# A change to a kernel

A Trainium2 kernel in Tile. Each change is traced through the code before it is run; then its result is given, and at the end why.

## The inputs

From the reference program:

~~~python
D_MODEL = 1024
BATCH = 1
SEQ = 1024
DEPTH = 1
DEC_BATCH = 8
DEC_SEQ = 1
PAST_LEN = 512
PAGE_SIZE = 128
D_MIX = D_MODEL
HEAD_DIM = 64
D_NSA = D_MIX // 2
N_HEADS = D_NSA // HEAD_DIM
N_KV = 2
GROUP = N_HEADS // N_KV
D_KV = 2 * N_KV * HEAD_DIM
CMP_BLOCK = 64
N_SELECT = 16
WINDOW = 512
Q_BLOCK = 64
D_POOL = D_MIX // 4
POOL_WINDOWS = (2, 4, 8, 16)
N_POOL_GROUPS = 4
POOL_GROUP_DIM = D_POOL // N_POOL_GROUPS
POOL_MAX = 16
D_GMLP = D_MIX - D_NSA - D_POOL
N_GMLP_GROUPS = 4
GMLP_GROUP_DIM = D_GMLP // N_GMLP_GROUPS
CHUNK = 128
D_IN = 2 * D_NSA + 3 * D_KV + 3 * N_HEADS + 2 * D_POOL + 3 * D_GMLP
EPS = 1e-6
NEG_INF = -1e30
SEL_FORCED = 1e4
SEL_INVALID = -1e4
kernel_name = 'hymba_nsa_pool_gmlp_step'
_first_inputs = setup_inputs
_narrow_inputs = setup_inputs
~~~

The reference program's inputs, by name, type and shape:

~~~text
x_prompt: float32 [1, 1024, 1024]
x_sample: float32 [8, 1, 1024]
cache_kv_cmp: float32 [1, 40, 128, 2, 2, 64]
cache_kv_sel: float32 [1, 40, 128, 2, 2, 64]
cache_kv_win: float32 [1, 8, 512, 2, 2, 64]
state_pool: float32 [1, 8, 15, 256]
page_table: int32 [8, 4]
norm_pre: float32 [1, 1024]
w_in: float32 [1, 1024, 3096]
cmp_pe: float32 [1, 2, 64, 64]
cmp_w1: float32 [1, 2, 64, 64]
cmp_w2: float32 [1, 2, 64, 64]
pool_w: float32 [1, 4, 64, 64]
pool_scale: float32 [1, 256]
gmlp_norm: float32 [1, 256]
gmlp_ws: float32 [1, 4, 128, 128]
gmlp_bs: float32 [1, 4, 128]
w_out: float32 [1, 1024, 1024]
norm_post: float32 [1, 1024]
~~~

## The kernel

This version passes the check below. Parts that the changes do not touch are left out, as marked.

~~~python
from contextlib import ExitStack
from inspect import isgeneratorfunction
import numpy as np
import concourse.bass as bass
import concourse.tile as tile
from concourse import mybir
from concourse._compat import with_exitstack
F32 = mybir.dt.float32
F16 = mybir.dt.float16
I32 = mybir.dt.int32
AF = mybir.ActivationFunctionType
ALU = mybir.AluOpType
AX = mybir.AxisListType
NT = 1032
CH = 344
NEG = -1e30
EPS = 1e-6
SLOTS = [(k, g) for g in range(4) for k in range(2)]
(G_KSK, G_KWK, G_KSV, G_KWV, G_Q, G_KCK, G_KCV, G_ZC0, G_U0, G_ZC1, G_U1,
 G_PIN0, G_ZB0, G_PIN1, G_ZB1, G_V0, G_ZA) = (0, 1, 2, 3, 4, 8, 9, 10, 11, 12, 13, 14, 15, 16, 17, 18, 19)
CP = {}
CT = {}
CE = {}
CD = {}
def _lay(table, items):
    o = 0
    for name, n in items:
        table[name] = (o, n)
        o += n
    return o
NCT = _lay(CT, [("ts", 1024), ("tw", 640)])
NCP = _lay(CP, [("tc", 128), ("mc", 128), ("sl", 8), ("bm", 8),
                ("cnt", 32), ("qsc", 4)])
# ... lines 34 to 40 stand in the diff
    nc = tc.nc
    V, S, G, Y = nc.vector, nc.scalar, nc.gpsimd, nc.sync
    PS = bass.MemoryType.PSUM
    fp = ctx.enter_context(tc.tile_pool(name="fp", bufs=2, space=PS))
    sp = ctx.enter_context(tc.tile_pool(name="sp", bufs=2, space=PS))
    op = ctx.enter_context(tc.tile_pool(name="op", bufs=2, space=PS))
    C = tc.alloc_tile_pool(name="C", bufs=1, side="left")
    W = tc.alloc_tile_pool(name="W", bufs=1, side="left")
    X = tc.alloc_tile_pool(name="X", bufs=1, side="left")
    RW = tc.alloc_tile_pool(name="RW", bufs=1, side="right")
    D = tc.alloc_tile_pool(name="D", bufs=1, side="right")
    ctx.enter_context(tc.manual_schedule())
    def mm(out, l, r, st, en):
        nc.tensor.matmul(out, lhsT=l, rhs=r, start=st, stop=en)
    bg = []
    posts = []
    hold = {}
    def bg_step():
        for g in list(bg):
            try:
                next(g)
            except StopIteration:
                bg.remove(g)
    def run_post(p):
        r = p() if p is not None else None
        if r is not None:
            bg.append(r)
            if not isgeneratorfunction(p):
                return
            try:
                next(r)
            except StopIteration:
                bg.remove(r)
    def flush():
        while posts:
            run_post(posts.pop(0))
    def need(*keys):
        n = 0
        while any(k not in hold for k in keys):
            flush()
            bg_step()
            n += 1
            assert n < 60, keys
    live = [0]
    now = [0.0]
    pool = [0.0]
    def later(us):
        pool[0] = max(pool[0], now[0]) + us
        return pool[0]
    def until(t):
        while now[0] < t:
            yield
    def busy(n=1):
        return "attn" in hold and live[0] + n > 5
    def grab(n=1):
        live[0] += n
    def wait(*keys):
        while any(k not in hold for k in keys):
            yield 0, None
    def settle():
        n = 0
        flush()
        while bg:
            bg_step()
            flush()
            n += 1
            assert n < 60
    def chunk(gen):
        r = next(gen, None)
        if r is None:
            return None
        flush()
        if r[1] is not None:
            posts.append(r[1])
        now[0] += r[0]
        return r[0]
    def drain(gen):
        while chunk(gen) is not None:
            pass
    cpt = C.tile([128, NCP], F32, name="cpt")
# ... lines 121 to 172 left out
        return W.tile(shape or [128, NT], dt, tag="t32", name=name, bufs=5)
# ... lines 174 to 191 left out
    def split_w(gi):
        raw = raws.pop(gi)
# ... lines 194 to 220 left out
    def sq_x(k):
        x = xraw.pop(k)
# ... lines 223 to 248 left out
    def nxt_load():
        if dloads:
            kind, b = dloads.pop(0)
# ... lines 252 to 318 left out
    p2 = op.tile([128, 512], F32, tag="o", name="p2")
    pq = op.tile([128, 512], F32, tag="o", name="pq")
    for k in range(4):
        t_mms(p2[:, :CH], ws2, 0, k, k == 0, False)
# ... lines 323 to 336 left out
    for k in range(4, 8):
        t_mms(p2[:, :CH], ws2, 0, k, False, k == 7)
# ... lines 339 to 380 left out
    order = [G_KSV, G_KWV, G_V0, "vg", G_Q, G_Q + 1, G_Q + 2, G_Q + 3, G_KCK, G_KCV,
             G_ZA, G_ZA + 1, G_ZA + 2, G_ZA + 3,
             G_ZC0, G_U0, G_ZC1, G_U1, G_PIN1, G_ZB1, G_PIN0, G_ZB0]
# ... lines 384 to 390 left out
    def tgroup(gi, scale, post, pre=None):
        while busy(2):
            yield 0, None
        grab()
        prefetch(gi)
        ws = wsp[gi]
        t = t32(f"t{gi}")
        for c in range(3):
            if c == 0 and pre is not None:
                evac(t, pre, c, scale)
                continue
            ps = fp.tile([128, 512], F32, tag="f", name=f"ps{gi}_{c}")[:, :CH]
            for k in range(8):
                t_mms(ps, ws, c, k, k == 0, k == 7)
            def done(c=c, ps=ps):
                evac(t, ps, c, scale)
                if c == 2:
                    return post(t)
            yield 3.5, done
# ... lines 410 to 430 left out
    def prep(kind, b):
        x = draw.pop((kind, b))
# ... lines 433 to 436 left out
    def dec_cmp():
# ... lines 438 to 441 left out
        for b in range(8):
# ... lines 443 to 446 left out
            hl = chl.pop(("c", b))
# ... lines 448 to 499 left out
    def cmp_attn(bt):
        yield from wait("kvc", "invg")
        while busy(3):
            yield 0, None
        grab(2)
        ps = fp.tile([128, 512], F32, tag="f", name=f"sc{bt}")
        for t4 in range(4):
            i = bt * 4 + t4
            for s in range(8):
                o = ps[:, t4 * 128 + s * 16:t4 * 128 + s * 16 + 16]
                mm(o, qa[:, i, s], kca[:, 0, s % 2], True, False)
                mm(o, qa[:, i, s], kca[:, 1, s % 2], False, True)
        def done():
            B4 = [128, 4, 8, 16]
            t = t32(f"ct{bt}", B4)
            tab = ccp("tc").rearrange("p (i n) -> p i n", n=16)[:, bt * 4:bt * 4 + 4]
            mk = ccp("mc").rearrange("p (i n) -> p i n", n=16)[:, bt * 4:bt * 4 + 4]
            tf = t.rearrange("p i s n -> p (i s) n")
            m = W.tile([128, 32], F32, tag="cm", name=f"cm{bt}", bufs=1)
            m3 = m.rearrange("p (i s) -> p i s", s=8)
            mb = m.unsqueeze(2).to_broadcast([128, 32, 16])
            V.tensor_tensor(t, ps.rearrange("p (i s n) -> p i s n", s=8, n=16),
                            tab.unsqueeze(2).to_broadcast(B4), ALU.add)
            yield
            V.tensor_reduce(m, tf, AX.X, ALU.max)
            V.tensor_tensor(tf, tf, mb, ALU.subtract)
            tq = t.rearrange("p i s n -> p i (s n)")
            V.tensor_tensor(t, t, ccp("sl").unsqueeze(1).unsqueeze(3).to_broadcast(B4), ALU.mult)
            S.activation(tq, tq, AF.Exp)
            yield
            V.tensor_tensor(t, t, mk.unsqueeze(2).to_broadcast(B4), ALU.mult)
            V.tensor_reduce(m, tf, AX.X, ALU.add)
            V.tensor_scalar(m, m, 1e-30, None, ALU.max)
            V.tensor_tensor(m3, m3, invg[:, bt * 4:bt * 4 + 4, :, 0], ALU.mult)
            V.reciprocal(m, m)
            V.tensor_tensor(tf, tf, mb, ALU.mult)
            hl = t32(f"chl{bt}", [128, 2, 512], F16)
            tt = t.rearrange("p i s n -> p (i s n)")
            S.activation(hl[:, 0], tt, AF.Copy)
            yield
            V.tensor_tensor(hl[:, 1], tt, hl[:, 0], ALU.subtract)
            Y.dma_start_transpose(out=pct[:, bt * 8:bt * 8 + 8], in_=hl.rearrange("p h c -> p (h c)"))
            hold[f"pct{bt}"] = 1
            grab(-2)
        yield 1.7, done
# ... lines 545 to 584 left out
    def dec_k():
        st = sp.tile([128, 2, 8, 4, 16], F32, tag="s", name="st")
        for b in range(8):
# ... lines 588 to 591 left out
            hl = chl.pop(("k", b))
# ... lines 593 to 607 left out
    def dec_soft():
# ... lines 609 to 638 left out
        s2 = sp.tile([128, 1024], F32, tag="s", name="s2")
        for br in range(2):
            o = s2[br * 64:br * 64 + 64, 512:520]
# ... lines 642 to 644 left out
        for j in range(4):
            nc.tensor.transpose(s2[:, j * 128:j * 128 + 128], sts[:, j].rearrange("p b h -> p (b h)"), cce("ident"))
        def done_b():
            pd = D.tile([128, 640], F32, tag="th", name="pd", bufs=1)
            V.tensor_tensor_reduce(pd[:, 0:520], s2[:, 0:520], cce("td"), cce("nsl"), 3e38, ALU.add, ALU.min,
# ... lines 650 to 684 left out
    def dec_v():
# ... lines 686 to 688 left out
        for b in range(8):
            if b < 7:
                prep("v", b + 1)
            hl = chl.pop(("v", b))
            if b == 0:
# ... lines 694 to 697 left out
                p2 = pcd[:, 0]
                mm(od[:, 0], vcd[:, 0], p2, False, False)
                mm(od[:, 0], vcd[0:64, 1], p2[0:64], False, False)
# ... lines 701 to 780 left out
    def vnorm():
        big = yza_t.pop("v")
# ... lines 783 to 805 left out
    def zagroup(c):
# ... lines 807 to 825 left out
        yield from half(1)
# ... lines 827 to 830 left out
            V.scalar_tensor_tensor(zt[:, 0], ps[:, 0:8], 1.0 / 64, R[:, 1024:NT], ALU.mult, ALU.mult)
            S.activation(zt[:, 1], zt[:, 0], AF.Tanh, scale=0.5)
            yield
            V.scalar_tensor_tensor(yzd[:, c], zt[:, 1], 1.0, zt[:, 0], ALU.add, ALU.mult)
            hold[f"zd{c}"] = 1
        yield 0.65, done_d
        yield from half(0)
    def dec_mix():
        need("zd0", "zd1", "zd2", "zd3")
        t = yzd
        for k in range(2):
            a = k * 64
            V.tensor_tensor(t[a:a + 64], oda[a:a + 64].rearrange("p (b k g) -> p k g b", k=2, g=4)[:, k],
                            yzd[a:a + 64], ALU.mult)
        V.tensor_scalar(t, t, 2.0 ** -11, None, ALU.mult)
        hilo(md[:, 0], md[:, 1], t)
        yield 0, None
    def post_silu(nm):
        def f(t):
            while busy():
                yield
            grab()
            y = t32(f"y{nm}")
            S.activation(y, t, AF.Tanh, scale=0.5)
            yield
            if nm[1] == "b":
                V.scalar_tensor_tensor(y, y, 1.0, t, ALU.add, ALU.mult)
            else:
                G.tensor_scalar(y, y, 1.0, None, ALU.add)
                G.tensor_tensor(y, y, t, ALU.mult)
                yield from until(later(4.0))
            grab(-1)
            yield
            hold[nm] = y
        return f
    def post_u(f2):
        def f(t):
            while f"zc{f2}" not in hold:
                yield
            G.tensor_tensor(t, t, hold.pop(f"zc{f2}"), ALU.mult)
            grab(-1)
            yield from until(later(2.3))
            hold[f"w{f2}"] = t
        return f
    def gmlp(f2):
        yield from wait("vn", f"w{f2}")
        while busy():
            yield 0, None
        grab()
        yc = t32(f"yc{f2}")
        def fin():
            V.tensor_scalar(yc[:, 1024:NT], vnd[:, f2], ccd("ws0")[:, f2:f2 + 1], ccd("bs0")[:, f2:f2 + 1],
                            ALU.mult, ALU.add)
            G.tensor_tensor(yc, yc, hold.pop(f"w{f2}"), ALU.mult)
            grab(-1)
            yield from until(later(2.3))
            yield
            S.activation(mxg[:, f2, 0], yc, AF.Copy)
            G.tensor_tensor(mxg[:, f2, 1], yc, mxg[:, f2, 0], ALU.subtract)
            grab(-1)
            yield from until(later(3.3))
            hold[f"mxg{f2}"] = 1
        for h in range(2):
            ps = fp.tile([128, 4, 128], F32, tag="f", name=f"gp{f2}{h}")
            for n4 in range(4):
                n = h * 4 + n4
                for g2 in range(2):
                    g = f2 * 2 + g2
                    o = ps[g2 * 64:g2 * 64 + 64, n4]
                    l0, l1 = vnh[:, 0, n, g * 64:g * 64 + 64], vnh[:, 1, n, g * 64:g * 64 + 64]
                    w0, w1 = wst[:, 0, g * 128:g * 128 + 128], wst[:, 1, g * 128:g * 128 + 128]
                    mm(o, l0, w0, True, False)
                    mm(o, l1, w0, False, False)
                    mm(o, l0, w1, False, True)
            def done(h=h, ps=ps):
                y4 = yc[:, h * 512:h * 512 + 512].rearrange("p (n i) -> p n i", i=128)
                V.scalar_tensor_tensor(y4, ps, 1.0 / 64, bst[:, f2].unsqueeze(1).to_broadcast([128, 4, 128]),
                                       ALU.mult, ALU.add)
                if h == 1:
                    return fin()
            yield 1.4, done
    def post_pin(f2):
        def f(t):
            while "mxg0" not in hold or "mxg1" not in hold:
                yield
            if "mx" not in hold:
                hold["mx"] = C.tile([128, 2, 2, NT], F16, tag="mxp", name="mxp")
            hl = hold["mx"][:, f2]
            dsh = W.tile([128, 8, 16], F32, tag="dsh", name=f"dsh{f2}", bufs=1)
            Y.dma_start(dsh[:, :, 0:15], A["stT"][f2])
            G.dma_start(A["o_pp"][f2], t[:, 1009:1024])
            for h in range(2):
                while busy():
                    yield
                grab()
                ab = t32(f"ab{f2}{h}", [128, 2, 528])
                a, b = ab[:, 0], ab[:, 1]
                if h == 0:
                    G.memset(ab[:, :, 0:16], 0.0)
                    G.tensor_copy(a[:, 16:17], t[:, 0:1])
                    G.tensor_tensor(a[:, 17:528], t[:, 1:512], t[:, 0:511], ALU.add)
                else:
                    G.tensor_tensor(a[:, 2:528], t[:, 498:1024], t[:, 497:1023], ALU.add)
                if f2 == 0:
                    G.tensor_tensor(b[64:128, 16:528], a[64:128, 16:528], a[64:128, 14:526], ALU.add)
                else:
                    l4, l8 = (16, 16) if h == 0 else (4, 8)
                    G.tensor_tensor(b[:, l4:528], a[:, l4:528], a[:, l4 - 2:526], ALU.add)
                    G.tensor_tensor(a[:, l8:528], b[:, l8:528], b[:, l8 - 4:524], ALU.add)
                    G.tensor_tensor(b[64:128, 16:528], a[64:128, 16:528], a[64:128, 8:520], ALU.add)
                yield from until(later(4.8 if f2 else 2.4))
                df = a[:, 16:528]
                c = slice(h * 512, h * 512 + 512)
                for k in range(2):
                    r = slice(k * 64, k * 64 + 64)
                    w = (2, 4, 8, 16)[f2 * 2 + k]
                    src = (a, b)[k]
                    n0 = 0
                    if h == 0:
                        n0 = 16
                        V.tensor_tensor(df[r, 0:16], src[r, 16:32], ccp("cnt")[r, f2 * 16:f2 * 16 + 16], ALU.mult)
                        V.tensor_tensor(df[r, 0:16], df[r, 0:16], t[r, 0:16], ALU.subtract)
                    V.scalar_tensor_tensor(df[r, n0:], src[r, 16 + n0:528], 1.0 / w, t[r, h * 512 + n0:h * 512 + 512],
                                           ALU.mult, ALU.subtract)
                S.activation(hl[:, 0, c], df, AF.Copy)
                if h == 1:
                    dd = W.tile([128, 2, 8], F32, tag="sd", name=f"sd{f2}", bufs=1)
                    V.tensor_copy(dsh[:, :, 15], t[:, 1024:NT])
                    G.dma_start(A["o_ps"][f2], dsh[:, :, 1:16])
                    for k in range(2):
                        r = slice(k * 64, k * 64 + 64)
                        w = (2, 4, 8, 16)[f2 * 2 + k]
                        V.tensor_reduce(dd[r, 0], dsh[r, :, 16 - w:16], AX.X, ALU.add)
                        V.scalar_tensor_tensor(dd[r, 1], dd[r, 0], 1.0 / w, t[r, 1024:NT], ALU.mult, ALU.subtract)
                    S.activation(hl[:, 0, 1024:NT], dd[:, 1], AF.Copy)
                yield
                G.tensor_tensor(hl[:, 1, c], df, hl[:, 0, c], ALU.subtract)
                tend = later(1.2)
                grab(-1)
            V.tensor_tensor(hl[:, 1, 1024:NT], dd[:, 1], hl[:, 0, 1024:NT], ALU.subtract)
            grab(-1)
            yield from until(tend)
            hold[f"dh{f2}"] = 1
        return f
    def poolmm(f2):
        yield from wait(f"dh{f2}", f"zb{f2}")
        mxp = hold["mx"]
        hl = mxp[:, f2]
        y = hold.pop(f"zb{f2}")
        w = wpl[:, :, f2 * 128:f2 * 128 + 128]
        def fin():
            S.activation(mxp[:, f2, 0], y, AF.Copy)
            G.tensor_tensor(mxp[:, f2, 1], y, mxp[:, f2, 0], ALU.subtract)
            grab(-1)
            yield from until(later(3.3))
            hold[f"mxp{f2}"] = 1
        for c in range(3):
            ps = fp.tile([128, 512], F32, tag="f", name=f"pp{f2}{c}")[:, :CH]
            c0 = c * CH
            mm(ps, w[:, 0], hl[:, 0, c0:c0 + CH], True, False)
            mm(ps, w[:, 0], hl[:, 1, c0:c0 + CH], False, False)
            mm(ps, w[:, 1], hl[:, 0, c0:c0 + CH], False, True)
            def done(c=c, c0=c0, ps=ps):
                V.scalar_tensor_tensor(y[:, c0:c0 + CH], ps, psc2[:, f2:f2 + 1], y[:, c0:c0 + CH],
                                       ALU.mult, ALU.mult)
                if c == 2:
                    return fin()
            yield 0.45, done
    qs = ccp("qsc")
    def weave(main, side, per):
        owed = 0.0
        while True:
            c = chunk(main)
            if c is None:
                return
            bg_step()
            owed += c
            while side and owed >= per:
                owed -= per
                if chunk(side[0]) is None:
                    side.pop(0)
                    continue
                bg_step()
    def group_q(g):
        return tgroup(G_Q + g, qs[:, g:g + 1], lambda t: post_q(g, t))
    side = [dec_cmp()]
    weave(tgroup(G_KSV, 1.0 / 64, lambda t: post_v(0, t), pre=p2[:, :CH]), side, PARAM["p0"])
    weave(tgroup(G_KWV, 1.0 / 64, lambda t: post_v(1, t)), side, PARAM["p0"])
    weave(vgroup(), side, PARAM["p0"])
    side.append(dec_gates())
    for g in range(4):
        weave(group_q(g), side, PARAM["p1"])
    flush()
    dec_q()
    side += [dec_k(), dec_soft()]
    weave(tgroup(G_KCK, 1.0 / 64, lambda t: post_kc(0, t)), side, PARAM["p2"])
    weave(tgroup(G_KCV, 1.0 / 64, lambda t: post_kc(1, t)), side, PARAM["p2"])
    side += [prompt_cmp(), dec_v()]
    Y.dma_start(ctt, A["ct"])
    for c in range(4):
        weave(zagroup(c), side, PARAM["p3"])
    while side:
        drain(side.pop(0))
    settle()
    D.release()
    AT = tc.alloc_tile_pool(name="AT", bufs=1, side="right", reuse_waits="tile")
    outp = {}
    live[0] = 0
    hold["attn"] = 1
    def spans(i):
        n = min(i + 1, 5)
        return (0, i + 1, 0), (1, n, i + 1)
    def qk(u):
        i, s0, nh = u
        nt = i + 1 + min(i + 1, 5)
        P = AT.tile([128, nh, nt * 128], F32, tag="P", name=f"P{i}_{s0}", bufs=2)
        sm = AT.tile([128, nh, 4], F32, tag="sm", name=f"sm{i}_{s0}", bufs=4)
        for h in range(nh):
            s = s0 + h
            k = s % 2
            r = slice(k * 64, k * 64 + 64)
            slope = 2.0 ** -(SLOTS[s][0] * 4 + SLOTS[s][1] + 1)
            ps = None
            banks = []
            for br, n, o in spans(i):
                T = n * 128
                if ps is None or n > 4 or i > 3:
# ... lines 1058 to 1066 left out
                banks.append((ps, z))
            for (br, n, o), (ps, z) in zip(spans(i), banks):
# ... lines 1069 to 1080 left out
        H = AT.tile([128, 2, nh, nt * 128], F16, tag="H", name=f"H{i}_{s0}", bufs=2)
# ... lines 1082 to 1098 left out
    def pv(u, pt):
        i, s0, nh = u
        nt = i + 1 + min(i + 1, 5)
        if s0 % 4 == 0:
            obank[i, s0 // 4] = op.tile([128, 512], F32, tag="o", name=f"O{i}_{s0 // 4}")
# ... lines 1104 to 1124 left out
    def combine(i, h):
        ob = obank.pop((i, h)).rearrange("p (s h d) -> p s h d", h=2, d=64)
# ... lines 1127 to 1143 left out
    def open_out():
        X.release()
        outp["O"] = tc.alloc_tile_pool(name="O", bufs=1, side="left", reuse_waits="tile")
        outp["gpb"] = outp["O"].tile([128, 1024], F32, name="gpb")
        bg.append(split_wo())
        yield 0.1, None
    def early_wo():
        load_wo(0)
        yield 0.1, None
# ... lines 1153 to 1155 left out
    def load_wo(q, pool=None):
        f = forder[q]
        if pool is None:
# ... lines 1159 to 1163 left out
        wot[f] = now[0] + 5.0
        G.dma_start(wor[f], A["wo"][f])
    def split_wo():
        todo = list(range(1, 8))
        def more():
            while todo and sum(free):
                if free[0]:
                    free[0] = 0
                    load_wo(todo.pop(0))
                elif busy():
                    return
                else:
                    free[1] -= 1
                    grab()
                    load_wo(todo.pop(0), W)
        free = [0, 2]
        more()
        for q, f in enumerate(forder):
            while f not in wor or now[0] < wot[f]:
                yield
                more()
            raw = wor.pop(f)
            w = outp["O"].tile([128, 2, 1024], F16, name=f"wo{f}")
            S.activation(w[:, 0], raw, AF.Copy, scale=64.0)
            V.scalar_tensor_tensor(w[:, 1], raw, 64.0, w[:, 0], ALU.mult, ALU.subtract)
            if f in wow:
                grab(-1)
                free[1] += 1
            else:
                free[0] = 1
            more()
            if q == 1:
                Y.dma_start(outp["gpb"], A["gpb"])
            outp[f] = w
            if q % 2:
                yield
                for x in forder[q - 1:q + 1]:
                    wo[x] = outp[x]
    def mixl(f, hl, i):
        if f < 4:
            return hold[f"ma{i}"][:, hl * 4 + f]
        t = hold["mx"] if f < 6 else mxg
        return t[:, (f - 4) % 2, hl, i * 128:i * 128 + 128]
    def outproj(i):
        O = outp["O"]
        xr = O.tile([128, 1024], F32, tag="xr", name=f"xr{i}", bufs=1)
        Y.dma_start(xr, A["xn"][i * 128:(i + 1) * 128])
        sq = O.tile([128, 4], F32, tag="sq", name=f"sq{i}", bufs=2)
        rows = {}
        while busy():
            yield 0, None
        grab()
        def fin():
            o32 = rows[0]
            G.tensor_tensor(sq[:, 2:3], sq[:, 0:1], sq[:, 1:2], ALU.add)
            G.tensor_scalar(sq[:, 2:3], sq[:, 2:3], 1.0 / 1024, 4096 * EPS, ALU.mult, ALU.add)
            G.tensor_tensor(sq[:, 3:4], sq[:, 2:3], nhalf[:, 0:1], ALU.pow)
            yield
            V.scalar_tensor_tensor(o32, o32, sq[:, 3:4], xr, ALU.mult, ALU.add)
            Y.dma_start(A["o_y"][i * 128:(i + 1) * 128], o32)
            grab(-1)
        for n in range(2):
            ps = fp.tile([128, 512], F32, tag="f", name=f"op{i}{n}")
            c = slice(n * 512, n * 512 + 512)
            for q, f in enumerate(forder):
                while f not in wo:
                    yield 0, None
                yield from wait(("mxg0", "mxg1", "mxp1", "mxp0")[q] if q < 4 else f"ma{i}")
                mm(ps, mixl(f, 0, i), wo[f][:, 0, c], q == 0, False)
                mm(ps, mixl(f, 0, i), wo[f][:, 1, c], False, False)
                mm(ps, mixl(f, 1, i), wo[f][:, 0, c], False, q == 7)
                if q < 7 and (q == 3 or len(wo) < 8):
                    yield (0.65 if len(wo) < 8 else 2.6), None
            def done(n=n, c=c, ps=ps):
                if n == 0:
                    rows[0] = t32(f"o32{i}", [128, 1024])
                o32 = rows[0]
                S.activation(o32[:, c], ps, AF.Square, accum_out=sq[:, n:n + 1])
                V.tensor_tensor(o32[:, c], ps, outp["gpb"][:, c], ALU.mult)
                if n == 1:
# ... lines 1244 to 1251 stand in the diff
        for dt in range(8):
            o = ps[:, dt * 8:dt * 8 + 8]
            for f in range(8):
                if f < 4:
                    r = md[:, 0, f], md[:, 1, f]
                else:
                    t = hold["mx"] if f < 6 else mxg
                    r = t[:, (f - 4) % 2, 0, 1024:NT], t[:, (f - 4) % 2, 1, 1024:NT]
                w = wo[f][:, :, dt * 128:dt * 128 + 128]
                mm(o, w[:, 0], r[0], f == 0, False)
                mm(o, w[:, 0], r[1], False, False)
                mm(o, w[:, 1], r[0], False, f == 7)
            if dt == 3:
                yield 2.6, None
        o32 = O.tile([128, 8, 8], F32, name="do32")
        both = W.tile([128, 2, 64], F32, tag="dsh", name="dsq", bufs=1)
        sq = both[:, 0]
        xsd = both[:, 1].rearrange("p (a b) -> p a b", a=8)
        Y.dma_start(xsd, A["xTs"])
        def done():
            S.activation(sq, ps[:, 0:64], AF.Square)
            V.tensor_copy(o32.rearrange("p a b -> p (a b)"), ps[:, 0:64])
            hold["dsq"] = 1
        yield 2.6, done
        yield from wait("dsq")
        ps2 = fp.tile([128, 512], F32, tag="f", name="dops2")
        mm(ps2[:, 0:64], one1, sq, True, True)
        def fin():
            r = O.tile([128, 8], F32, name="dor")
            V.tensor_reduce(r, ps2[:, 0:64].rearrange("p (d b) -> p b d", b=8), AX.X, ALU.add)
            V.tensor_scalar(r, r, 1.0 / 1024, 4096 * EPS, ALU.mult, ALU.add)
            G.tensor_tensor(r, r, nhalf[:, 0:8], ALU.pow)
            yield
            V.tensor_tensor(o32, o32, r.unsqueeze(1).to_broadcast([128, 8, 8]), ALU.mult)
            V.tensor_tensor(o32, o32, ccd("gpost").unsqueeze(2).to_broadcast([128, 8, 8]), ALU.mult)
            V.tensor_tensor(o32, o32, xsd, ALU.add)
            Y.dma_start(A["o_yd"], o32)
        yield 0.2, fin
    units = []
    for i in range(7, -1, -1):
# ... lines 1292 to 1325 stand in the diff
    G.dma_start(A["o_kww"], A["cwin"])
    for st in range(n + 3):
        t0 = now[0]
        flush()
        u = units[st - 1] if 1 <= st <= n else None
        if u is not None:
            P, sm = pend[u]
            H = norm_a(u, P, sm)
        if st < n:
            pend[units[st]] = qk(units[st])
        if u is not None:
# ... lines 1337 to 1348 stand in the diff
            pv(v, pend.pop(v))
            e = v[1] + v[2]
            if e % 4 == 0:
# ... lines 1352 to 1361 stand in the diff
def _consts():
    f = np.float32
    p = np.arange(128)[:, None]
    cp = np.zeros((128, NCP), f)
    ce = np.zeros((128, NCE), f)
    ct = np.zeros((128, NCT), f)
    def put(t, lay, name, v):
        o, n = lay[name]
        t[:, o:o + n] = np.asarray(v, f).reshape(-1, n) if np.ndim(v) else v
    j = np.arange(1024)[None, :]
    d = p - (j - 896)
    put(ct, CT, "ts", np.where(d >= 0, -d.astype(f), f(NEG)))
    j = np.arange(640)[None, :]
    d = p - j + 512
    put(ct, CT, "tw", np.where((d >= 0) & (d < 512), -d.astype(f), f(NEG)))
    i = np.arange(8)[None, :, None]
    n = np.arange(16)[None, None, :]
    d = 128 * i + p[:, :, None] - (64 * (n + 1) - 1)
    put(cp, CP, "tc", np.where(d >= 0, -d.astype(f), f(NEG)).reshape(128, 128))
    put(cp, CP, "mc", (d >= 0).reshape(128, 128))
    heads = np.array([k * 4 + g for k, g in SLOTS])
    sl = 2.0 ** -(heads + 1.0)
    put(cp, CP, "sl", np.broadcast_to(sl[None], (128, 8)))
    put(cp, CP, "bm", (p // 16) == np.arange(8)[None])
    t = np.arange(16)[None]
    cnt = np.zeros((128, 2, 16))
    for f2 in range(2):
        w = np.where(p < 64, (2, 8)[f2], (4, 16)[f2])
        cnt[:, f2] = 1.0 / np.minimum(w, t + 1)
    put(cp, CP, "cnt", cnt.reshape(128, 32))
    g = np.arange(4)[None]
    put(cp, CP, "qsc", 2.0 ** ((p // 64) * 4 + g + 1) / 512.0)
    put(ce, CE, "ident", np.eye(128))
    put(ce, CE, "bones", (p // 64) == (np.arange(128)[None] // 64))
    put(ce, CE, "tril", p <= np.arange(128)[None])
    b = (p // 8) % 8
    h = p % 8
    put(ce, CE, "oneh", b == np.arange(8)[None])
    s = np.arange(512)[None]
    d = 512 - s + 0 * p
    ok = (p < 64) | (d < 512)
    td = np.concatenate([np.where(ok, -d.astype(f), f(NEG)),
                         np.where(b == np.arange(8)[None], f(0), f(NEG))], axis=1)
    put(ce, CE, "td", td)
    c = np.arange(64)[None]
    put(ce, CE, "tcd", np.where(b == c // 8, -(512.0 - (64 * (c % 8 + 1) - 1)), NEG))
    gs = np.zeros((128, 8, 3))
    for x in range(128):
        gs[x, SLOTS.index((h[x, 0] // 4, h[x, 0] % 4))] = 1.0
    put(ce, CE, "gsel", gs.reshape(128, 24))
    put(ce, CE, "nsl", -(2.0 ** -(h + 1.0)))
    return cp, ce, ct
_SPEC = {
    "o_y": (1024, 1024), "o_yd": (128, 8, 8), "o_kc": (2, 128, NT), "o_ks": (2, 128, NT), "o_kw": (2, 128, NT),
    "o_kww": (8, 511, 256), "o_pp": (2, 128, 15), "o_ps": (2, 128, 8, 15), "o_gv": (128, 256),
    "o_gvs": (128, 2, 8),
}
def _layout(inp):
    a = {k: np.asarray(v) for k, v in inp.items()}
    c = np.ascontiguousarray
    x = a["x_prompt"][0]
    xs = a["x_sample"][:, 0]
    r = {}
    xT = np.concatenate([x.T, xs.T], axis=1)
    r["xT"] = c(xT.reshape(8, 128, NT))
    r["xTs"] = c(xs.T.reshape(8, 128, 8).transpose(1, 0, 2))
    r["xn"] = c(x)
    r["xs"] = c(xs)
    w = a["w_in"][0]
    cols = np.cumsum([0, 512, 256, 256, 256, 24, 512, 256, 256, 256, 256, 256])
    q, kc, ks, kw, gl, za, pin, zb, u, v, zc = [w[:, cols[i]:cols[i + 1]] for i in range(11)]
    perm = lambda m: m.reshape(-1, 2, 4, 64).transpose(0, 2, 1, 3).reshape(-1, 512)
    q, za = perm(q), perm(za)
    gl = gl.reshape(-1, 2, 4, 3).transpose(0, 2, 1, 3).reshape(-1, 24)
    wt = [ks[:, :128], kw[:, :128], ks[:, 128:], kw[:, 128:]]
    wt += [q[:, i * 128:i * 128 + 128] for i in range(4)]
    wt += [kc[:, :128], kc[:, 128:], zc[:, :128], u[:, :128], zc[:, 128:], u[:, 128:],
           pin[:, :128], zb[:, :128], pin[:, 128:], zb[:, 128:], v[:, :128]]
    wt += [za[:, i * 128:i * 128 + 128] for i in range(4)]
    kt = lambda m: m.reshape(8, 128, -1).transpose(1, 0, 2)
# ... lines 1442 to 1483 left out
def kernel(**inputs):
    import concourse.bacc as bacc
    from concourse.bass_utils import run_bass_kernel_spmd
# ... lines 1487 to 1509 left out
~~~

## The check

Each version is built for the chip and then run in the instruction-level simulator with its race detector on. The run must end, and the outputs must be finite and agree with the reference within bounds. A version can fail by a data race, a semaphore race, a deadlock, NaN or inf, wrong values, a read of memory that it has not written, or a refusal by the build. The simulator fills memory that was never written with NaN and refuses most reads of bytes that still belong to an earlier tile. Tile gives a tile its slot at its first write; tiles of one tag take their slots in the order in which the code first writes them, while other ready work may be reordered; a deadlock over slots is found when the kernel is built.

## Change 1, to the kernel above

~~~diff
--- before.py
+++ after.py
@@ -34,7 +34,7 @@
 NCE = _lay(CE, [("ident", 128), ("bones", 128), ("tril", 128), ("oneh", 8), ("td", 520), ("tcd", 64),
                 ("gsel", 24), ("nsl", 1)])
 NCD = _lay(CD, [("gpre", 8), ("gpost", 8), ("psc", 2), ("gn", 2), ("ws0", 2), ("bs0", 2)])
-PARAM = {"step": 4.8, "p0": 4.0, "p1": 4.0, "p2": 1.8, "p3": 2.5}
+PARAM = {"s1": 7, "s2": 5.4, "banks": 2, "p0": 4.0, "p1": 4.0, "p2": 1.8, "p3": 2.5}
 NCX = 128 + 256 + 256
 @with_exitstack
 def tile_hymba(ctx: ExitStack, tc: tile.TileContext, A: dict):
@@ -1244,8 +1244,8 @@
                     return fin()
             yield 2.6, done
     def dec_out():
+        yield from wait("mxp0", "mxp1", "mxg0", "mxg1")
         O = outp["O"]
-        yield from wait("mxp0", "mxp1", "mxg0", "mxg1")
         while len(wo) < 8:
             yield 0, None
         ps = fp.tile([128, 512], F32, tag="f", name="dops")
@@ -1292,34 +1292,36 @@
         nh = (4, 2, 2, 1, 1, 1, 1, 1)[i]
         units += [(i, s, nh) for s in range(0, 8, nh)]
     fill = []
+    side = []
     def take(budget):
-        while budget > 0 and fill:
+        banks = 0
+        c = 0
+        while side and c == 0:
+            c = chunk(side[0])
+            if c is None:
+                side.pop(0)
+                c = 0
+            elif c == 0:
+                break
+        if c:
+            budget -= c
+            banks = 1
+        while budget > 0 and fill and banks < PARAM["banks"]:
             c = chunk(fill[0])
             if c is None:
                 fill.pop(0)
                 continue
             if c == 0:
                 break
+            banks += len(posts) > 0
             budget -= c
         return min(budget, 0.0)
-    def mixed(a, b, *keys):
-        yield from wait(*keys)
-        for x in a:
-            yield x
-            y = next(b, None)
-            if y is not None and y[0]:
-                yield y
-        yield from b
-    fill += [cmp_attn(1), dec_mix(),
-             mixed(tgroup(G_ZC0, 1.0 / 64, post_silu("zc0")), cmp_attn(0)),
-             tgroup(G_U0, 1.0 / 128, post_u(0)),
-             mixed(tgroup(G_ZC1, 1.0 / 64, post_silu("zc1")), gmlp(0)),
-             mixed(tgroup(G_U1, 1.0 / 128, post_u(1)), iter(()), "mxg0"),
-             mixed(tgroup(G_PIN1, 1.0 / 64, post_pin(1)), gmlp(1)),
-             mixed(tgroup(G_ZB1, 1.0 / 64, post_silu("zb1")), iter(()), "mxg1"),
-             mixed(tgroup(G_PIN0, 1.0 / 64, post_pin(0)), poolmm(1)), early_wo(),
-             mixed(tgroup(G_ZB0, 1.0 / 64, post_silu("zb0")), iter(()), "mxp1"),
-             open_out(), poolmm(0)]
+    fill += [tgroup(G_ZC0, 1.0 / 64, post_silu("zc0")), tgroup(G_U0, 1.0 / 128, post_u(0)),
+             tgroup(G_ZC1, 1.0 / 64, post_silu("zc1")), tgroup(G_U1, 1.0 / 128, post_u(1)),
+             tgroup(G_PIN1, 1.0 / 64, post_pin(1)), tgroup(G_ZB1, 1.0 / 64, post_silu("zb1")),
+             tgroup(G_PIN0, 1.0 / 64, post_pin(0)), early_wo(), tgroup(G_ZB0, 1.0 / 64, post_silu("zb0")),
+             open_out()]
+    side += [cmp_attn(1), dec_mix(), cmp_attn(0), gmlp(0), gmlp(1), poolmm(1), poolmm(0), dec_out()]
     pend = {}
     n = len(units)
     owed = 0.0
@@ -1337,12 +1339,12 @@
             pend[u] = norm_b(u, P, sm, H)
         bg_step()
         if st >= n:
-            take(PARAM["step"])
+            take(PARAM["s2" if "O" in outp else "s1"])
         else:
             i, s0, nh = units[st]
             size = nh * (i + 1 + min(i + 1, 5))
             now[0] += 0.19 * size
-            owed = take(owed + PARAM["step"] - 0.19 * size)
+            owed = take(owed + PARAM["s2" if "O" in outp else "s1"] - 0.19 * size)
             now[0] = max(now[0], t0 + 0.33 * size + 0.8)
         if st >= 3:
             v = units[st - 3]
@@ -1352,10 +1354,10 @@
                 run_post(lambda: combine(v[0], v[1] // 4))
             if e == 8:
                 fill.append(outproj(v[0]))
-    fill.insert(1, dec_out())
-    while fill:
+    while fill or side:
         take(1.0)
         bg_step()
+        now[0] += 1.0
     settle()
     for p in (AT, RW, outp["O"], W, C):
         p.release()
~~~

### Trace

1. The hunks, in order.
 - `PARAM`: `step` 4.8 becomes `s1` 7, `s2` 5.4 and `banks` 2.
 - `dec_out`: the wait on the four mix keys moves above `O = outp["O"]`. It touches the tile names in O, tag "dsh" in W, and the fp tiles "dops" and "dops2".
 - `take`: at most one costed chunk of `side[0]`, then chunks of `fill[0]` while `banks < 2`. It touches the emission order of fp tiles (tag "f", 2 slots).
 - `mixed` is removed, and with it the waits on "mxg0" (before U1), "mxg1" (before ZB1) and "mxp1" (before ZB0). The tgroups go to `fill`; both `cmp_attn`, `dec_mix`, both `gmlp`, both `poolmm` and `dec_out` go to `side`.
 - The loop budget uses `s1` before `open_out` and `s2` after it.
 - Tail: `dec_out` is no longer inserted into `fill`; the loop runs while `fill or side`, and `now[0] += 1.0` is added.

2. `dec_out` and `outp["O"]`. Is the key missing when it is read? The read now follows mxp0, which needs `poolmm(0)`, which needs zb0. But `open_out` follows ZB0 in `fill`, and poolmm(0)'s three chunks plus its `fin` take several takes after zb0. `open_out` has no wait of its own and is the next fill entry once ZB0's last chunk is emitted. The new line order also helps, because a generator started early would otherwise read the key at once. This closes.

3. The fp slots with two streams. `chunk` calls `next`, then `flush`, then appends the new post. Chunk a writes bank 0, chunk b writes bank 1 and then emits a's evacuation, and chunk c takes bank 0 with its reader already emitted. Mixing side and fill through the same `posts` list keeps this rule for whole-bank chunks.

4. Chunks that keep a bank open. `outproj` writes at q=0 and can yield at each q while `len(wo) < 8`. It then waits for "mxp0" at q=3 with its bank open. `poolmm(0)` in `side` emits three fp tiles meanwhile. Does the second of them need outproj's bank? If a slot is taken from whatever is free, the first poolmm bank is free again by then. If slots rotate strictly, the bank is held by matmuls that come later on the same queue. The printed lines do not state the slot choice, so this stays a risk without a verdict.

5. `dec_out` against `outproj`. `dops` is open over the dt==3 yield, and outproj's bank is open over the q==3 yield. Each closes without another allocation, and the following outproj bank comes after the flush of the earlier one. Two banks suffice here.

6. The live count (limit 5). `cmp_attn(1)` starts at live 0 and goes to 2; ZC0 makes 3. `cmp_attn(0)` needs live ≤ 2. The first softmax returns its 2 after about three `bg_step`s, while ZC0 still takes three chunks, so live falls to about 2 and `cmp_attn(0)` gets in. Later, a tgroup starts only at live ≤ 3 and leaves 4, so `post_pin` (needs ≤ 4) can always get its `ab`. No count stall appears.

7. Tags with bufs=1 behind the removed waits. `post_pin` does `dsh = W.tile([128, 8, 16], F32, tag="dsh", ... bufs=1)` and at once `Y.dma_start(dsh[:, :, 0:15], A["stT"][f2])`. The last use is in the h==1 pass: `V.tensor_copy(dsh[:, :, 15], ...)`, the `o_ps` DMA and `V.tensor_reduce(... dsh[r, :, 16 - w:16] ...)`. "sd" has the same form, with its last read after the loop. Both instances first loop on `while "mxg0" not in hold or "mxg1" not in hold`. Can post_pin(0) write dsh0 before post_pin(1) has emitted the last reads of dsh1?

8. The old code: ZB1 started only after mxg1, so ZB1's three chunks and PIN0's three chunks stood between the start of post_pin(1) and post_pin(0). Now PIN1, ZB1 and PIN0 run without regard to mxg1.

9. Running it by hand. Let U be the step in which U1's last chunk is emitted. For i=7 size is 13, so the budget is 7 − 2.47 = 4.53 against 3.5 per tgroup chunk: about 1.3 chunks a step, or 0.9 with a gmlp chunk of 1.4. w1 is held about U+1; gmlp(1) emits its banks about U+1 and U+2. `done` for h=1 is not a generator function, so `fin` starts at the next `bg_step`, U+3. It waits 2.3, yields, waits 3.3, and holds mxg1 about U+6. post_pin(1) then writes dsh1.

10. Meanwhile nine fill chunks (PIN1, ZB1, PIN0) at 0.9, 0.9 and then 1.3 a step end near U+8. PIN0's gate `busy(2)` near U+5 sees yc1, the PIN1 tile and the ZB1 tile, which is 3, so it starts. post_pin(0) starts about U+8 or U+9, with mxg1 already held.

11. post_pin(1) from U+6: `busy()` does not delay `ab` even while ZB1's silu holds its second tile. Pass h=0 takes `until(later(4.8))`, a yield, and the subtraction; h=1 takes `until(later(4.8))` again before the first dsh1 use. That use falls about U+9 to U+11. So the dsh0 write is likely emitted on Y before the V and GpSimd instructions that end dsh1. If mxg1 comes later still, both generators leave the wait in the same round, and the overlap is certain.

12. What follows: the order is manual, and one slot serves both tiles. The first write of dsh0 must await the release of dsh1, which needs instructions that the emitted order places after it. Tiles of the tag get their slot at the first write in code order, so the dsh0 write holds up everything emitted after it on Y, and if what ends dsh1 depends on any of that, neither can go on. That is a cycle over a slot, not a silent overwrite. The step numbers rest on estimated rates and can shift by one or two.

13. The tail. `side` is drained together with `fill`; time now moves by 1.0, so `until` and `wot` finish. With `units` done, `take(1.0)` still gives side one chunk. It ends if nothing above sticks.

14. Weighing. The operands are unchanged, so there is no new legality question. Step 2 closes; steps 3, 5 and 6 close. Step 4 depends on an unstated slot choice. Steps 7 to 12 give a likely slot cycle on "dsh", opened by removing the mxg1 wait, and it would be met at the build. The forecast is a deadlock, with a pass possible if post_pin(1) ends before PIN0's last chunk.

Verdict before the run: it deadlocks (chance of passing: 40 in 100).

### Result

The version deadlocked.

~~~text
DeadlockException: Deadlock detected!
Tile dsh0_5492 (needed by I-5493, InstDMACopy from kernel.py::920) is waiting for a slot of tag 'dsh' of pool 'W' (bufs=1); all of that tag's slots are held by dsh1_5477.
Tile H5_5_5637 (needed by I-5638, InstActivation from kernel.py::1085) is waiting for a slot of tag 'H' of pool 'AT' (bufs=2); all of that tag's slots are held by H5_3_5527, H5_4_5576.
If the tiles on a line above must be live at the same time, raise bufs= for their tag or give some of them another tag.
  line 1496, in kernel: with tile.TileContext(nc) as tc:
~~~

## Trying a fix

Steps 7 to 12 found it: dsh0_5492, written by the DMA at line 920, awaits dsh1_5477, tag "dsh", bufs=1. H5_5_5637 is likely stuck behind it. post_pin(0) must await dh1, which also covers "sd"; ungated ZB0 could let outproj take the fifth count.

~~~diff
--- before.py
+++ after.py
@@ -912,5 +912,5 @@
     def post_pin(f2):
         def f(t):
-            while "mxg0" not in hold or "mxg1" not in hold:
+            while "mxg0" not in hold or "mxg1" not in hold or (f2 == 0 and "dh1" not in hold):
                 yield
             if "mx" not in hold:
@@ -1294,4 +1294,7 @@
     fill = []
     side = []
+    def gated(gen, *keys):
+        yield from wait(*keys)
+        yield from gen
     def take(budget):
         banks = 0
@@ -1320,5 +1323,6 @@
              tgroup(G_ZC1, 1.0 / 64, post_silu("zc1")), tgroup(G_U1, 1.0 / 128, post_u(1)),
              tgroup(G_PIN1, 1.0 / 64, post_pin(1)), tgroup(G_ZB1, 1.0 / 64, post_silu("zb1")),
-             tgroup(G_PIN0, 1.0 / 64, post_pin(0)), early_wo(), tgroup(G_ZB0, 1.0 / 64, post_silu("zb0")),
+             tgroup(G_PIN0, 1.0 / 64, post_pin(0)), early_wo(),
+             gated(tgroup(G_ZB0, 1.0 / 64, post_silu("zb0")), "mxp1"),
              open_out()]
     side += [cmp_attn(1), dec_mix(), cmp_attn(0), gmlp(0), gmlp(1), poolmm(1), poolmm(0), dec_out()]
~~~

`dh1` is held only after every use of dsh1 and sd1 is emitted, so neither second tile can wait on later instructions. While ZB0 waits for `mxp1`, the PIN1, ZB1 and PIN0 tiles count 3, leaving room for `ab`. Afterwards PIN0, ZB0 and outproj count 3, and the wo loads return theirs. Remaining risks are the open fp banks of outproj beside poolmm(0) and dec_out, and left-out lines. A pass is more likely than not. Chance of passing: 72 in 100.

The patched version passed the check.

The run confirms that the two edits together close the "dsh" cycle; it tested neither alone, and the patched version was not run on a chip. The `dh1` wait cures the fault and covers "sd"; `dsq`, also tagged "dsh", already follows "mxp0". The pool bodies no longer overlap. The ZB0 gate restores one of the three removed waits; that `outproj` would otherwise stall the count is unproven. The H5_5 reading guesses at left-out lines.

## Why change 1 failed

With one slot to a tag and the order on each engine kept, the first tile's last use must not depend on work queued behind the second tile's first write; emitting that last use before the second tile's first write makes sure of it. `tc.manual_schedule()` is read here as keeping the emitted order; its definition is not printed, but the message fits that reading. In the kernel before the change, ZB1 waited for "mxg1", which put the chunks of ZB1 and PIN0 between the two `post_pin` bodies: distance, not a lock.

On a chip. The build stops while the instructions are being ordered, so no program exists and nothing reaches a chip.

The trace in hindsight. The forecast was right. Steps 7 and 8 decided it: bufs=1, a write at once, last reads in the second pass, and the removed wait. The rounds in steps 9 to 11 do not fit the message. Step 9 takes its budget from i=7, while the tiles named beside the deadlock are H5_3 to H5_5, so the units were at about i=5, where the size is 11 and the budget 7 − 2.09 = 4.91. Steps 9 and 10 also put two or three rounds between the starts of the two bodies. The tile numbers dsh1_5477 and dsh0_5492 are only 15 apart, while H5_3 and H5_4, one round apart, differ by 49, which suggests that the bodies started in about the same round, the case that step 11 names last. Step 6 claims too much when it says that `post_pin` can always get its `ab`: from a count of 4, `post_silu` or `outproj` can each take the fifth, and `outproj` can then hold it while it waits for "mxp1". No run shows such a stall. The doubt of step 4 about how fp slots are chosen is not settled by the failure. The patched version keeps `side`, `dec_out` and the order of `fill`, with ZB0 gated, and that arrangement of banks builds and runs in the simulator. Step 7 also named "sd"; the message does not list it, and the `dh1` wait covers it because `dd` is last read before that key is set.

To carry over. When the emitted order is kept and a change removes waits between two generators that share a bufs=1 tag, check that the first one's last read of the tile is emitted before the second one's first write; spacing by chunks or time estimates does not guarantee it.
